# A change to a kernel

A Trainium2 kernel in raw Bass. Each change is traced through the code before it is run; then its result is given, and at the end why.

## The inputs

From the reference program:

~~~python
D_MODEL = 1024
BATCH = 1
SEQ = 256
DEPTH = 2
SSD_HEADS = 16
SSD_HEAD_DIM = 64
D_SSD = SSD_HEADS * SSD_HEAD_DIM
SSD_GROUPS = 2
SSD_STATE = 128
SSD_CONV = 4
SSD_CHUNK = 256
CONV_DIM = D_SSD + 2 * SSD_GROUPS * SSD_STATE
ATT_HEADS = 8
ATT_HEAD_DIM = 128
D_ATT = ATT_HEADS * ATT_HEAD_DIM
IDX_HEADS = 8
IDX_HEAD_DIM = 64
TOPK_MAX = 256
Q_BLOCK = 128
ROPE_THETA = 500000.0
ATT_ROPE_DIM = ATT_HEAD_DIM // 4
IDX_ROPE_DIM = IDX_HEAD_DIM // 4
D_MIX = D_SSD + D_ATT
D_FF = 2816
EPS = 1e-6
MIX_SPLITS = (D_SSD, CONV_DIM, SSD_HEADS, D_ATT, D_ATT, D_ATT,
              IDX_HEADS * IDX_HEAD_DIM, IDX_HEAD_DIM, IDX_HEADS)
SPLIT_POINTS = tuple(int(p) for p in np.cumsum(MIX_SPLITS)[:-1])
D_IN_PROJ = sum(MIX_SPLITS)
GRID_W = 64
CTX_LEN = 256
HEAD_DIM = 64
CONV_W = 512
CONV_K = 31
NA_HEADS = 8
NA_W = NA_HEADS * HEAD_DIM
NA_KH_MAX = 8
NA_KW = 16
NA_QCW = 16
NA_KCW = 32
NA_NCB = GRID_W // NA_QCW
GQA_Q_HEADS = 8
GQA_KV_HEADS = 2
N_BRANCH = 3
NEG = -1e30
def setup_inputs(seed=0):
    out = dict(first_inputs(seed))
    for name, value in second_inputs(seed + 1).items():
        if name != "x":
            out[name + "_2"] = value
    return out
def setup_inputs(seed=0):
    import zlib
    import numpy as np
    out = dict(_drawn_inputs(seed))
    spreads = {}
    factors = {'ssd_norm': 2.9,
     'norm_ffn2': 4.273,
     'final_norm': 2.768,
     'b_mod_2': 4.257,
     'norm1_g_2': 6.229,
     'norm2_g_2': 2.67,
     'conv_b_2': 8.0,
     'conv_ln_g_2': 6.093,
     'conv_ln_b_2': 8.0,
     'na_rpb_2': 8.0,
     'q_norm_g_2': 8.0,
     'k_norm_g_2': 8.0}
    for name, (base, spread) in spreads.items():
        noise = np.random.default_rng([zlib.crc32(name.encode()), seed]).standard_normal(out[name].shape)
        drawn = base * np.exp(spread * noise) if base else spread * noise
        out[name] = jnp.asarray(drawn.astype(out[name].dtype))
    for name, factor in factors.items():
        out[name] = (out[name] * factor).astype(out[name].dtype)
    return out
~~~

## The kernel

This version passes the check below. Parts that the changes do not touch are left out, as marked.

~~~python
from contextlib import ExitStack
import concourse.bass as bass
from concourse import mybir
F32 = mybir.dt.float32
F32R = mybir.dt.float32r
I32 = mybir.dt.int32
ALU = mybir.AluOpType
ACT = mybir.ActivationFunctionType
AX = mybir.AxisListType
P = 128
D = 1024
T = 256
KD = D // P
DEPTH = 2
FF = 2816
# ... lines 16 to 19 left out
SSD_H, SSD_P = 16, 64
# ... lines 21 to 25 left out
COL_Z, COL_XBC, COL_DT, COL_QKV, COL_QI, COL_KI = 0, 1024, 2560, 2576, 5648, 6160
N_KW = 72
IDX_SCALE = 64 ** -0.5
ATT_SCALE = 128 ** -0.5
# ... lines 30 to 35 left out
GRID = 64
RPB_R, RPB_C = 15, 31
# ... lines 38 to 41 left out
PC = 256
# ... lines 43 to 81 left out
    out, item, thirds = [], 0, 0
# ... lines 83 to 110 left out
MIX_ITEM = FF_IN_PIECES + FF_OUT_PIECES // 3
# ... lines 112 to 116 left out
    item, piece = MIX_ITEM + BEFORE_QKV, MIX_PIECE + BEFORE_QKV
# ... lines 118 to 143 left out
def weave(layer):
    steps = {}
    def put(slot, what, b, n, parts):
        for part in range(parts):
            steps[slot + part] = (what, b, n, part, parts)
        return slot + parts
    last = layer == DEPTH - 1
    at = -1
    for n in range(3):
        if last and n == 2:
            at = put(at, "mean", 0, 0, 1)
        at = put(at, "gate", 0, n, 2)
    at = put(at if last else at + 1, "var" if last else "mean", 0, 0, 1)
    at = put(at, "gate", 0, 3, 2)
    if not last:
        at = put(at, "var", 0, 0, 1) + 1
    for n in range(4):
        at = put(at, "branch", 0, n, 1 if last else 2)
    for n in range(4):
        at = put(at, "gate", 1, n, 2)
    for n in range(4):
        at = put(at, "branch", 1, n, 1 if last else 2)
    for n in range(4):
        at = put(at, "gate", 2, n, 2 if last and n < 3 else 4)
    return steps
WEAVES = [weave(layer) for layer in range(DEPTH)]
N_PROJ2 = sum(n for _, n in PROJ2)
def woven_items():
    items = []
    for steps in WEAVES:
        at, order = {}, []
        for slot in sorted(steps):
            what, b, n, part, parts = steps[slot]
# ... lines 177 to 191 left out
def layer2_pieces(item, layer):
    out = []
    at = 0
# ... lines 195 to 206 left out
    for half in halves_of(layer):
# ... lines 208 to 218 left out
        self.slot, self.use, self.before = slot, use, before
# ... lines 220 to 232 left out
    item = DEPTH * ITEMS1
# ... lines 234 to 248 left out
        item = item_end
    return out
PIECES = plan_pieces()
PARAMS = {}
def param_rows():
    at = 0
# ... lines 255 to 263 left out
def program(nc, g, out):
    with ExitStack() as ctx:
        address = {}
        def sb(name, cols, dt=F32):
            address[name] = -(-nc.sbuf_base // 32) * 32
            return ctx.enter_context(nc.sbuf_tensor(name, [P, cols], dt))
        def sem(name):
            return ctx.enter_context(nc.semaphore(name))
        ring = sb("ring", NW * SLOT)
        xT = sb("xT", 2 * KD * T)[:, :].rearrange("p (h c t) -> p h c t", h=2, c=KD)
        hT_flat = sb("hT", 2 * KD * T)
        hT = hT_flat[:, :].rearrange("p (h c t) -> p h c t", h=2, c=KD)
        sq_flat = sb("sq", 2 * KD * T)
        sq = sq_flat[:, :].rearrange("p (h c t) -> p h c t", h=2, c=KD)
        R = sb("R", 12288)
        Q = sb("Q", 6144)
        G = sb("G", 3584)
        A2 = sb("A2", 2048)
        gkT = sb("gkT", 512)
        bias_na = sb("bias_na", 2 * T)[:, :].rearrange("p (b j) -> p b j", b=2)
        params = sb("params", PARAM_TILES * P)
        modraw = sb("modraw", DEPTH * 96)
        ident = sb("ident", P)
        ones = sb("ones", P)
        tri = sb("tri", 2 * T)[:, :].rearrange("p (s l) -> p s l", s=2)
        caus = sb("caus", 2 * T)[:, :].rearrange("p (s l) -> p s l", s=2)
        namask = sb("namask", T)
        gain_qk = sb("gain_qk", DEPTH * 2 * HD)[:, :].rearrange("p (l k d) -> p l k d", l=DEPTH, k=2)
# ... lines 292 to 298 stand in the diff
            return G[:, 0:KD * T].rearrange("p (h c t) -> p h c t", h=1, c=KD)
        sq_sum = G[:, KD * T:KD * T + 2 * T]
        slots = [ring[:, i * SLOT:(i + 1) * SLOT] for i in range(NW)]
        def over(name, place, start, cols):
            return nc.alloc_sbuf_tensor_at(name, [P, cols], F32R, offset=address[place] + 4 * start)[:, :]
        uppers = [over("upper0", "Q", 0, SLOT), over("upper1", "sq", 0, SLOT), over("upper2", "sq", SLOT, SLOT)]
        lowers = [over(f"lower{i}", "ring", i * SLOT, SLOT) for i in range(NW)]
        h_pair = over("h_pair", "hT", 0, 2 * KD * T).rearrange("p (c e t) -> p c e t", c=KD, e=2)
# ... lines 307 to 355 left out
        def h2_low(k, first, nh, t0=0, t=T):
# ... lines 357 to 360 left out
        y2_up, y2_low = chunks_over("y2_up", "hT", 0, KD), chunks_over("y2_low", "R", 4096, KD)
# ... lines 362 to 367 left out
        stage = Q[:, 0:2048].rearrange("p (s n) -> p s n", s=2)
        ctx_stage = Q[:, 2048:4096].rearrange("p (s n) -> p s n", s=2)
        prow = Q[:, 2048:2048 + PARAM_TILES * P].rearrange("p (s n) -> p s n", s=PARAM_TILES)
        pos_int = Q[0:2, 2816:2944].bitcast(I32)
        pos_row = Q[0:2, 2944:3072]
        angle = Q[:, 3072:3072 + 256].rearrange("p (i s f) -> p i s f", i=8, s=2)
        rp_raw = Q[:, 4096:4096 + 2 * RPB_C].rearrange("p (s c) -> p s c", s=2)
# ... lines 375 to 381 stand in the diff
        top8 = take(16).rearrange("p (s k) -> p s k", s=2)
        wi = take(16).rearrange("p (s k) -> p s k", s=2)
        dcol = take(16)
        mx, nmx, rsum, rinv = [take(8).rearrange("p (b s) -> p b s", b=4) for _ in range(4)]
        gss = take(40).rearrange("p (s h) -> p s h", s=4)
        pos_col = take(2)
# ... lines 388 to 393 stand in the diff
        cos2 = trig2[:, 0:64].rearrange("p (s r f) -> p s r f", s=2, r=2)
        sin2 = trig2[:, 64:128].rearrange("p (s r f) -> p s r f", s=2, r=2)
        freq_row = angle[:, 7, 0, :]
        root = pT[1]
        psum = [ctx.enter_context(nc.psum_tensor(f"bank{i}", [P, 512], F32)) for i in range(8)]
        pair = [(psum[0], psum[1]), (psum[2], psum[3])]
        M = psum[4:8]
        rpb_scratch = nc.dram_tensor("rpb_scratch", (DEPTH * 8 * RPB_R, PADC), F32, kind="Internal").ap()
        def pcol(name, i=0, layer=None, per=0):
            at = PARAMS[name][0] + i
            if layer is None:
                return params[:, at:at + 1]
            at += layer * per
            return params[:, at:at + 1]
# ... lines 408 to 418 left out
        sq_ready, ssq_filled, root_ready = sem("sq_ready"), sem("ssq_filled"), sem("root_ready")
        h_ready, h_scaled = sem("h_ready"), sem("h_scaled")
        up_ready, low_ready, third_used = sem("up_ready"), sem("low_ready"), sem("third_used")
# ... lines 422 to 452 left out
            "lcent_ready", "lsq_ready", "lnorm_ready", "ln_ready"))
        y2_ready = sem("y2_ready")
        up2_ready, low2_ready = sem("up2_ready"), sem("low2_ready")
# ... lines 456 to 461 stand in the diff
        class Chain:
            def __init__(self, eng, sem_, base=0):
                self.eng, self.sem, self.base, self.n = eng, sem_, base, 0
# ... lines 465 to 471 left out
        def param_dmas():
            views = {"conv_w": "l k (c p) -> (l k c) p", "conv_w_2": "l k (c p) -> (l k c) p",
                     "final_norm": "(c p) -> c p", "final_g_2": "(c p) -> c p", "c_ctx_2": "(c p) -> c p"}
            cuts = []
            for name, (first, count) in PARAMS.items():
                rows_ = g[name].rearrange(views.get(name, "l (c p) -> (l c) p"), p=P)
                done = 0
                while done < count:
                    n = min(count - done, P - (first + done) % P)
                    cuts.append((name, first + done, n, rows_[done:done + n, :]))
# ... lines 482 to 487 stand in the diff
        ITEM2 = DEPTH * ITEMS1
        PIECE2 = DEPTH * PIECES1
        def pairs_of(l):
            last = l == DEPTH - 1
            u = []
            for fam in ("na", "g"):
                u += [(fam, c, qt) for c in range(4) for qt in range(2)]
                if not last:
                    u += [(fam + "c", c, 0) for c in range(4)]
            return u
        def completed(layer, i):
            what, b, n, part, parts = WEAVES[layer].get(i, (None, 0, 0, 0, 1))
            return (what if part == parts - 1 else None), b, n
        def filled(eng, item):
            eng.wait_ge(gemm_filled, (item + (FILLED_START + 1)))
        def evicted(eng, item):
            eng.wait_ge(pair_free[item % 2], (item // 2 + 2))
        def all_evicted(eng, end):
            evicted(eng, end + (-1))
            evicted(eng, end + (-2))
# ... lines 508 to 558 left out
        def _(sp):
            def rows(w, l):
                return w[l:l + 1].rearrange("a (k p) n -> p (a k) n", p=P)
            def source(name, i, l):
                if name in ("ffn1_in", "ffn2_in", "ffn_in"):
                    w = rows(g["w_ffn_in_2" if name == "ffn_in" else "w_" + name], l)
                    at = (i // 2) * PC + (i % 2) * FF
# ... lines 566 to 577 left out
                if name in ("xbc", "dt", "kw", "qidx", "qkv", "z"):
                    at, n = {"xbc": (COL_XBC, PC), "dt": (COL_DT, SSD_H), "kw": (COL_KI, N_KW), "qidx": (COL_QI, PC),
# ... lines 580 to 592 left out
                at = {"gkv": C2_GKV, "gq": C2_GQ, "nak": C2_NAK, "naq": C2_NAQ, "nav": C2_NAV,
                      "gate_a": C2_GATE, "gate_b": C2_GATE + D, "gate_c": C2_GATE + 2 * D}[name] + i * PC
                return rows(g["w_in_2"], l)[:, :, at:at + PC], KD, PC
            sp.wait_ge(params_landed, 16 * len(param_dmas()))
            sp.wait_ge(consts_landed, 16 * N_CONSTS)
            for piece in PIECES:
                src, k, cols = source(piece.name, piece.i, piece.layer)
                if piece.before is not None:
                    ended(sp, piece.before)
                dst = slots[piece.slot][:, 0:k * cols].rearrange("p (k n) -> p k n", k=k)
                if piece.name == "glu":
                    for e in range(2):
                        sp.dma_start(dst[:, :, 128 * e:128 * (e + 1)], src[:, :, e, :]).then_inc(landed[piece.slot], 16)
                    continue
                if piece.name == "branch_c":
                    for e in range(2):
# ... lines 609 to 619 stand in the diff
            pool.wait_ge(rp_zero, 1)
            pool.dma_start(rp_raw[0:120],
                           g["na_rpb_2"].rearrange("l h r c -> (l h r) c").rearrange("(s p) c -> p s c", p=120))\
                .then_inc(rp_landed, 16)
# ... lines 624 to 629 left out
            def scale_pass(f):
                for i in range(1, 4):
                    pool.wait_ge(sq_ready, 4 * f.norm + i + 1)
# ... lines 633 to 637 left out
                for q in range(KF // 2):
# ... lines 639 to 642 left out
                    pool.tensor_tensor(buf, buf, r, ALU.mult).then_inc(gate_scaled, 1)
                    pool.wait_ge(silu_ready, f.hidden(q))
                    pool.tensor_tensor(buf, buf, r, ALU.mult).then_inc(glu_scaled, 1)
# ... lines 646 to 652 left out
            for l in range(DEPTH):
                chain = Chain(pool, pool_done, l * POOL_CHAIN1)
                items = l * ITEMS1
                mix = items + MIX_ITEM
# ... lines 657 to 683 left out
            for layer in range(DEPTH):
                last = layer == DEPTH - 1
                nT = T if last else 2 * T
# ... lines 687 to 689 left out
                def load_bias(n):
# ... lines 691 to 693 left out
                    for rr in range(2):
                        first = (layer * 8 + h) * RPB_R + RPB_R // 2 - (2 * qt + rr)
# ... lines 696 to 740 left out
        def _(act):
            act.dma_start(ident[:, :], g["c_ident"]).then_inc(ident_landed, 16)
            act.dma_start(stage, g["x"].rearrange("a (s p) n -> p (a s) n", p=P)).then_inc(x_landed, 16)
            for name, first, count, src in param_dmas():
                act.dma_start(prow[first % P:first % P + count, first // P, :], src).then_inc(params_landed, 16)
# ... lines 746 to 759 left out
            for v, name in enumerate(("c_2", "c_ctx_2")):
                at = PARAMS[name][0]
                act.activation(cc[:, :, v], params[:, at:at + KD], ACT.Silu).then_inc(cc_ready, 1)
# ... lines 763 to 765 left out
            def item_done(first):
                return lambda i: evicted(act, first + i)
            def split2_up(pos):
                piece = PIECES[pos]
                has_landed(act, pos)
# ... lines 771 to 777 stand in the diff
                                   ACT.Square).then_inc(sq_ready, 1)
                if f:
                    split_up(f, (0))
                for pos_ in pieces:
                    split2_up(pos_)
                act.wait_ge(ssq_filled, (n + 1))
                act.activation(root[:, 0:nh * T], M[0][:, 0:nh * T], ACT.Sqrt, bias=eps_col, scale=1.0 / D)\
                   .then_inc(root_ready, 1)
# ... lines 786 to 794 left out
            def gained(f, i, x_done):
                x_done(i)
                act.activation(G[:, 2 * T * i:2 * T * (i + 1)].rearrange("p (c t) -> p c t", c=2),
                               xT[:, 0, 2 * i:2 * i + 2, :], ACT.Square).then_inc(sq_ready, 1)
                for c in (2 * i, 2 * i + 1):
                    act.activation(f.h[:, c, 0, :], xT[:, 0, c, :], ACT.Identity, scale=f.gain(c)).then_inc(h_up_ready, 1)
# ... lines 801 to 803 left out
            def ffn(f, shift=None):
                if not f.gain:
                    for c in range(KD):
                        act.wait_ge(h_whole_ready, ((f.n - 2 * DEPTH) * KD + (c + 1)))
                        act.activation(h_up[:, c, :], h_whole[:, c, :], ACT.Identity, bias=shift(c))\
                           .then_inc(h_up_ready, 1)
                    for p in range(1, NUP):
                        split_up(f, (p))
                for p in range(FF_IN_PIECES):
                    it, q = f.item + p, p // 2
                    filled(act, it)
                    if p % 2 == 0 and not f.gain:
                        evicted(act, it)
                        act.activation(glu[q % 3], glu[q % 3], ACT.Silu).then_inc(silu_ready, 1)
                    split_up(f, p + NUP)
                    if p == 0 and f.gain:
                        act.wait_ge(ssq_filled, f.norm + 1)
                        act.activation(root[:, 0:T], M[0][:, 0:T], ACT.Sqrt, bias=eps_col, scale=1.0 / D)\
                           .then_inc(root_ready, 1)
                    if p % 2 == 1 and f.gain:
                        act.wait_ge(gate_scaled, f.hidden(q))
                        act.activation(glu[q % 3], glu[q % 3], ACT.Silu).then_inc(silu_ready, 1)
                    if f.gain and p % 2 == 0 and q:
                        hidden_up(f, q - 1)
                    if p % 2 == 1 and not f.gain:
                        hidden_up(f, q)
                if f.gain:
                    hidden_up(f, KF // 2 - 1)
                for p in range(FF_IN_PIECES, FF_PIECES):
                    if p + NUP < FF_PIECES or f.next:
                        f.used(act, p)
                        split_ahead(f, p)
                    n, third = divmod(p - FF_IN_PIECES, 3)
                    if f.next and n and third == 0:
                        gained(f.next, n - 1, item_done(f.item + FF_IN_PIECES))
                if f.next:
                    gained(f.next, 3, item_done(f.item + FF_IN_PIECES))
            def glu_gate(it, n, nT):
                filled(act, it)
                act.activation(glu[n % 2][:, 0:nT], pair[it % 2][1][:, 0:nT], ACT.Sigmoid).then_inc(glu_ready, 1)
# ... lines 844 to 852 left out
            def exp_unit(u0, i):
                b, buf = i % 3, sm(i)
                act.wait_ge(nmx_ready, (u0 + (i + 1)))
                for r in range(2):
                    ins = act.activation(buf[:, T * r:T * (r + 1)], buf[:, T * r:T * (r + 1)], ACT.Exp,
                                         bias=nmx[:, b, r:r + 1], scale=ATT_SCALE, accum_out=rsum[:, b, r:r + 1])
                ins.then_inc(exp_ready, 1)
            def exp_pair(u0, j, kind):
                for e in range(2):
# ... lines 862 to 866 left out
                    for r in range(n_grp):
                        ins = act.activation(buf[:, r * w:(r + 1) * w], src[:, r * w:(r + 1) * w], ACT.Exp,
                                             bias=nmx[:, b, r:r + 1], scale=-1.0, accum_out=rsum[:, b, r:r + 1])
# ... lines 870 to 885 left out
            for l in range(DEPTH):
                items, poss = l * ITEMS1, l * PIECES1
                norm = l * 3
# ... lines 889 to 894 left out
                mix = items + MIX_ITEM
# ... lines 896 to 907 left out
                act.activation(dte, dte, ACT.Ln, bias=1.0).then_inc(dt_ln, 1)
# ... lines 909 to 937 left out
                for u in range(8):
# ... lines 939 to 941 left out
                    for e in range(2):
                        ins = act.activation(relu_buf[:, u % 2, T * e:T * (e + 1)], M[2 * e + u % 2][:, 0:T], ACT.Relu,
                                             scale=IDX_SCALE)
# ... lines 945 to 955 left out
                        act.activation(seg[h % 2], seg[h % 2], ACT.Exp).then_inc(decay_ready, 1)
                    take_fills("head", h - 1)
                for gr in range(2):
# ... lines 959 to 964 stand in the diff
                                   scale=2.0 / D).then_inc(yroot_ready, 1)
                for j in range(8):
                    act.wait_ge(qkT_filled, (l * 8 + (j + 1)))
# ... lines 968 to 988 left out
            n_norm = 3 * DEPTH + 1
            def shift(layer):
                for c in range(KD):
                    act.wait_ge(h_scaled, layer * KD + c + 1)
                    for hf in range(2):
                        ins = act.activation(h2_up[:, hf, c, :], h2_whole[hf][:, c, :], ACT.Identity,
                                             bias=mod[:, layer, c, hf:hf + 1])
                    ins.then_inc(h2_up_ready, 1)
            for layer in range(DEPTH):
                last = layer == DEPTH - 1
                nh, nT = (1, T) if last else (2, 2 * T)
                _, item_end = layer2_pieces(item, layer)
                def x_done(i, layer=layer, item=item):
                    if layer == 0:
# ... lines 1003 to 1009 stand in the diff
                def up_of(n, pos=pos):
                    if n < MIX2_PIECES and PIECES[pos + n].n is not None:
                        split2_up(pos + n)
                for n in range(4):
                    glu_gate(item + n, n, nT)
# ... lines 1015 to 1078 left out
                for j in range(5):
                    act.wait_ge(gT_filled, 5 * layer + j + 1)
                    if j < 4:
                        act.activation(gqT[:, j, 0:nT], M[j][:, 0:nT], ACT.Copy, scale=-HD_SCALE).then_inc(gT_ready, 1)
# ... lines 1083 to 1085 left out
                def norm_part(what):
                    it = item + WOVEN_ITEMS[layer][what, 0, 0]
                    filled(act, it)
                    func, bias, src = (ACT.Copy, 0.0, banks(it)[0][:, 0:nT]) if what == "mean" else \
                                      (ACT.Sqrt, eps_col, banks(it)[0][:, 0:nT])
                    act.activation(lroot[:, 0:nT], src, func, bias=bias, scale=1.0 / CONV2).then_inc(pair_free[it % 2], 1)
                for i in range(max(WEAVES[layer]) + 1):
# ... lines 1093 to 1113 left out
                    if what == "mean":
                        act.wait_ge(lcent_ready, layer + 1)
                        act.activation(lnsq[:, :, 0:nT], cout[:, :, 0:nT], ACT.Square).then_inc(lsq_ready, 1)
                    elif what == "var":
                        for c in range(KC2):
                            act.wait_ge(lnorm_ready, KC2 * layer + c + 1)
                            act.activation(cout[:, c, 0:nT], cout[:, c, 0:nT], ACT.Silu,
                                           bias=pcol("conv_ln_b_2", KC2 * layer + c),
                                           scale=pcol("conv_ln_g_2", KC2 * layer + c)).then_inc(ln_ready, 1)
# ... lines 1123 to 1126 left out
                for m in range(KD):
                    act.wait_ge(y2_ready, 16 * layer + 8 + m + 1)
                    act.activation(y2_up[:, m, 0:nT], y2[:, m, 0:nT], ACT.Copy).then_inc(y2_up_ready, 1)
                up_of(33)
                up_of(34)
                for half in halves_of(layer):
                    at_item, at_piece, n = ffn2_at(layer, half)
                    f = SplitFFN((n), (item + at_item), (pos + at_piece))
                    squares((n_norm), 1, item_done(f.item + (-4)), f, half)
                    n_norm += 1
# ... lines 1137 to 1143 stand in the diff
            pe.sem_inc(third_used, FILLED_START)
            for free in pair_free:
                pe.sem_inc(free, 1)
            def start_item(it):
                pe.wait_ge(pair_free[it % 2], (it // 2 + 1))
                return pair[it % 2]
# ... lines 1150 to 1160 left out
            def sum_squares(n, nh):
                for c in range(KD):
                    if c % 2 == 0:
                        pe.wait_ge(sq_ready, (n * 4 + (c // 2 + 1)))
                    mm = pe.matmul(M[0][:, 0:nh * T], ones[:, :], squares_of(nh)[:, :, c, :], start=c == 0,
                                   stop=c == KD - 1)
                mm.then_inc(ssq_filled, 1)
# ... lines 1168 to 1176 left out
            def form2_b(it, w, x, cols, n_k, nT, first=0, part=0, parts=1, before_k=None):
                bank = start_item(it) if part == 0 else pair[it % 2]
                order = [(n // n_k, n % n_k) for n in range(2 * n_k)]
                if before_k:
                    order = [(b, k) for k in range(n_k) for b in range(2)]
                per = 2 * n_k // parts
# ... lines 1183 to 1191 left out
            def form2_a(it, w, n_tiles):
                bank = start_item(it)
                up, low = w
                for s in range(n_tiles):
                    o = bank[s // 2][:, PC * (s % 2):PC * (s % 2 + 1)]
                    t0 = 128 * (s % 2)
                    for k in range(KD):
                        x_up = h2_up[:, s // 2, k, t0:t0 + 128]
                        x_low = h2_low(k, s // 2, 1, t0, 128).rearrange("p a t -> p (a t)")
                        cols = slice(k * PC, (k + 1) * PC)
# ... lines 1202 to 1207 left out
            def ffn(f, h_before):
                for p in range(FF_IN_PIECES):
                    it = f.item + p
                    bank = start_item(it)
                    pe.wait_ge(low_ready, (f.split(p) + 1))
                    up, low = f.upper(p), f.lower(p)
                    early = [(b, k) for k in range(6) for b in range(2)] if p == 0 else []
                    for b, k in early + [(b, k) for b in range(2) for k in range(KD) if (b, k) not in early]:
                        if p == 0 and b == 0:
                            pe.wait_ge(h_ready, (h_before + (k + 1)))
                        c = k * PC + 128 * b
                        mm = split_products(bank[b], up, low, slice(c, c + 128), f.h[:, k], k == 0, k == KD - 1)
                    mm.then_inc(gemm_filled, 1)
                    if p == 0 and f.gain:
                        pe.wait_ge(sq_sum_step, 3 * (f.n + 1))
                        for e in range(2):
                            mm = pe.matmul(M[0][:, 0:T], ones[:, :], sq_sum[:, T * e:T * (e + 1)], start=e == 0,
                                           stop=e == 1)
                        mm.then_inc(ssq_filled, 1)
                for p in range(FF_IN_PIECES, FF_PIECES):
                    n, third = divmod(p - FF_IN_PIECES, 3)
                    it = f.item + (FF_IN_PIECES + n)
                    bank = start_item(it) if third == 0 else pair[it % 2]
                    k0, k1 = 8 * third, min(8 * third + 8, KF)
                    if n == 0:
                        pe.wait_ge(hid_ready, (f.n * (KF // 2) + k1 // 2))
                    pe.wait_ge(low_ready, (f.split((p)) + 1))
                    up, low = f.upper(p), f.lower(p)
                    for b in range(2):
                        for k in range(k0, k1):
                            c = (k - k0) * PC + 128 * b
# ... lines 1239 to 1249 stand in the diff
                    mm.then_inc(gemm_filled, 1)
            def form_a(it, w, cols, n_tiles):
                bank = start_item(it)
                for s in range(n_tiles):
                    o = bank[s // 2][:, cols * (s % 2):cols * (s % 2 + 1)]
                    for k in range(KD):
                        mm = pe.matmul(o, hT[:, s // 2, k, 128 * (s % 2):128 * (s % 2 + 1)],
                                       w[:, k * cols:(k + 1) * cols], start=k == 0, stop=k == KD - 1)
# ... lines 1258 to 1310 left out
            for n in range(PARAM_TILES):
# ... lines 1312 to 1314 left out
                mm = pe.transpose(M[n // 4][:, 128 * (n % 4):128 * (n % 4) + rows_], prow[0:rows_, n, :],
                                  ident[0:rows_, 0:rows_])
# ... lines 1317 to 1320 left out
            pe.transpose(M[2][:, 0:2], pos_row, ident[0:2, 0:2]).then_inc(small_filled, 1)
            pe.wait_ge(cc_ready, 3)
            pe.wait_ge(mod_sum_ready, 1)
            for l in range(DEPTH):
# ... lines 1325 to 1338 stand in the diff
                def mixer_output(n, src):
                    form_b(items + (MIXO_ITEM + n), arrived(poss + (MIXO_PIECE + n)), lambda k: src[:, k, :], PC, KD, T)
                def fill(kind, i):
                    for what, n in FILLS.get((kind, i), ()):
                        it = items + FILL_ITEM[what, n]
                        if what == "qkv":
                            form_a(it, arrived(poss + FILL_PIECE[what, n]), PC, 2)
                        elif what == "mod":
                            w = arrived(poss + FILL_PIECE[what, n])
                            bank = start_item(it)[0]
                            for k in range(KD):
                                j = MOD_W * (k % 4)
                                mm = pe.matmul(bank[j:j + MOD_W, 0:PC], cc[:, k, :], w[:, k * PC:(k + 1) * PC],
# ... lines 1352 to 1467 left out
            n_norm, n_h = 3 * DEPTH + 1, 3 * DEPTH
            for layer in range(DEPTH):
                last = layer == DEPTH - 1
                nh, nT = (1, T) if last else (2, 2 * T)
                sum_squares((n_norm), 2)
                for n in range(4):
                    form2_b(item + n, split2(pos + n), h2(nh), PC, KD, nT,
                            before_k=(lambda k: pe.wait_ge(h_ready, KD * n_h + k + 1)) if n == 0 else None)
                n_norm, n_h = n_norm + 1, n_h + 1
# ... lines 1477 to 1532 left out
                def between(i):
                    what, b, n, part, parts = WEAVES[layer].get(i, (None, 0, 0, 0, 1))
# ... lines 1535 to 1554 left out
                for i in range(4):
                    form2_b(item + WOVEN_ITEMS[layer]["out", 0, i], split2(pos + 31 + i),
                            lambda k: (y2_up[:, k, 0:nT], y2_low[:, k, 0:nT]), PC, KD, nT,
                            before_k=(lambda k: pe.wait_ge(y2_split, KD * layer + k + 1)) if i == 0 else None)
                for half in halves_of(layer):
                    at_item, at_piece, n = ffn2_at(layer, half)
                    sum_squares((n_norm), 1)
                    ffn(SplitFFN((n), (item + at_item), (pos + at_piece)), (KD * n_h))
# ... lines 1563 to 1576 stand in the diff
            start(dve.memset(eps_col, EPS))
            dve.memset(cc, 0.0).then_inc(cc_zeroed, 1)
            dve.wait_ge(ident_landed, 16)
            dve.tensor_reduce(mod_sum, ident[:, :].rearrange("p (j v) -> p v j", v=MOD_W)[:, 0:2, :], AX.X, ALU.add)\
               .then_inc(mod_sum_ready, 1)
            for j in range(4):
                dve.wait_ge(x_turned, j + 1)
                dve.tensor_copy(xT[:, 0, 2 * j:2 * j + 2, :], M[j][:, :].rearrange("p (c t) -> p c t", c=2))\
# ... lines 1585 to 1592 left out
            dve.tensor_copy(pos_col, M[2][:, 0:2]).then_inc(params_ready, 1)
# ... lines 1594 to 1623 left out
            def normed(n, gain, nh, chain, dst, signal, scaled=None):
                dve.wait_ge(root_ready, (n + 1))
                chain(dve.reciprocal(root[:, 0:nh * T], root[:, 0:nh * T]))
                chain.settle()
                for c in range(KD):
                    for hf in range(nh):
                        ins = dve.scalar_tensor_tensor(out=dst[:, hf, c, :], in0=xT[:, hf, c, :],
                                                       scalar=gain(c, hf), in1=root[:, hf * T:(hf + 1) * T],
                                                       op0=ALU.mult, op1=ALU.mult)
                    ins.then_inc(signal, 1)
# ... lines 1634 to 1643 left out
            def gained_low(f, i):
                for c in (2 * i, 2 * i + 1):
                    dve.wait_ge(h_up_ready, (f.n * KD + (c + 1)))
                    dve.scalar_tensor_tensor(out=f.h[:, c, 1, :], in0=xT[:, 0, c, :], scalar=f.gain(c),
                                             in1=f.h[:, c, 0, :].bitcast(F32), op0=ALU.mult, op1=ALU.subtract)\
                       .then_inc(h_ready, 1)
# ... lines 1650 to 1653 left out
            def plain_h(f, norm_n, gain, chain, half, shift):
                split_low(f, (0))
                dve.wait_ge(root_ready, (norm_n + 1))
                chain(dve.reciprocal(root[:, 0:T], root[:, 0:T]))
                chain.settle()
                def low_part(c):
                    dve.wait_ge(h_up_ready, (f.n * KD + (c + 1)))
                    dve.scalar_tensor_tensor(out=h_low[:, c, :], in0=h_whole[:, c, :], scalar=shift(c),
                                             in1=h_up[:, c, :].bitcast(F32), op0=ALU.add, op1=ALU.subtract)\
                       .then_inc(h_ready, 1)
                for c in range(KD):
                    dve.scalar_tensor_tensor(out=h_whole[:, c, :], in0=xT[:, half, c, :],
                                             scalar=gain(c, half),
                                             in1=root[:, 0:T], op0=ALU.mult, op1=ALU.mult)\
                       .then_inc(h_whole_ready, 1)
                    if c >= 2:
                        low_part(c - 2)
                for c in range(KD - 2, KD):
# ... lines 1672 to 1678 stand in the diff
                    for b in range(2):
                        dst = glu[q % 3][:, T * b:T * (b + 1)] if p % 2 == 0 else hid_whole[:, 2 * q + b, :]
                        ins = dve.tensor_reduce(dst, pair[it % 2][b][:, :].rearrange("p (e t) -> p t e", e=2), AX.X,
# ... lines 1682 to 1685 left out
                    if p == 0 and f.gain:
                        dve.wait_ge(root_ready, f.norm + 1)
                        dve.reciprocal(root[:, 0:T], root[:, 0:T]).then_inc(r_ready, 1)
# ... lines 1689 to 1703 left out
                for p in range(FF_IN_PIECES, FF_PIECES):
                    split_ahead(f, p)
                    n, third = divmod(p - FF_IN_PIECES, 3)
                    if third == 2:
                        it = f.item + (FF_IN_PIECES + n)
                        filled(dve, it)
                        for part in range(2):
                            for b in range(2):
                                m = 2 * n + b
                                ins = dve.scalar_tensor_tensor(out=xT[:, half, m, :],
                                                               in0=pair[it % 2][b][:, T * part:T * (part + 1)],
                                                               scalar=residual_gain(m, half), in1=xT[:, half, m, :],
                                                               op0=ALU.mult, op1=ALU.add)
                            if part == 0:
# ... lines 1718 to 1723 stand in the diff
                    gained_low(f.next, 3)
            def glu_gated(it, n, nT, glu0, out_ap):
                dve.wait_ge(glu_ready, (glu0 + n + 1))
                src, gl = pair[it % 2][0][:, 0:nT], glu[n % 2][:, 0:nT]
                src, gl = [v.rearrange("p (h t) -> p h t", t=T) for v in (src, gl)]
                dve.tensor_tensor(out_ap, gl, src, ALU.mult).then_inc(pair_free[it % 2], 1)
            def residual(item, n_items, halves, gain, first=0):
                for n in range(n_items):
                    it = item + n
                    filled(dve, it)
                    for b in range(2):
                        m = 2 * (first + n) + b
                        for n_, hf in enumerate(halves):
                            ins = dve.scalar_tensor_tensor(out=xT[:, hf, m, :],
# ... lines 1738 to 1741 left out
            def mask_unit(u0, i, chain):
# ... lines 1743 to 1751 left out
                dve.tensor_scalar(nmx[:, b, :], mx[:, b, :], -ATT_SCALE, None, ALU.mult).then_inc(nmx_ready, 1)
            def mask_pair(u0, j, kind, masked, bias_n):
                for e in range(2):
# ... lines 1755 to 1766 left out
                    bias = bias_na[:, e, :].rearrange("p (r c) -> p r c", c=GRID)
                    dve.tensor_tensor(local_s, local_bank, backwards(bias), ALU.subtract).then_inc(s_masked, 1)
# ... lines 1769 to 1786 left out
            for l in range(DEPTH):
                items, poss, norm = l * ITEMS1, l * PIECES1, l * 3
# ... lines 1789 to 1797 left out
                mix = items + MIX_ITEM
# ... lines 1799 to 1830 left out
                dve.scalar_tensor_tensor(out=adt, in0=dt, scalar=-1.0, in1=head_rows(exp_a), op0=ALU.mult,
                                         op1=ALU.mult).then_inc(adt_ready, 1)
# ... lines 1833 to 1857 left out
                def gate_y(c):
                    dve.wait_ge(y_evicted, (heads + (2 * c + 2)))
                    dve.tensor_tensor(ysT[:, c, :], ysT[:, c, :], zT[:, c, :], ALU.mult).then_inc(y_gated, 1)
# ... lines 1861 to 1867 left out
                for i in range(SSD_H + 2):
                    if 1 <= i < SSD_H + 1:
# ... lines 1870 to 1876 left out
                        dve.scalar_tensor_tensor(out=mt[h % 2][:, T:384], in0=seg[h % 2][:, T:384],
                                                 scalar=dt[:, 1, h:h + 1], in1=cbm[:, h // 8, 1, 128:T],
                                                 op0=ALU.mult, op1=ALU.mult).then_inc(mt_ready, 1)
# ... lines 1880 to 1942 left out
            bias = params[:, b0:b0 + 96].rearrange("p (l c) -> p l c", l=DEPTH)
# ... lines 1944 to 1952 left out
            for layer in range(DEPTH):
                for c, name in ((8, "norm1_g_2"), (32, "norm2_g_2")):
                    at = PARAMS[name][0] + KD * layer
# ... lines 1956 to 1960 left out
            n_norm = 3 * DEPTH + 1
            for layer in range(DEPTH):
                last = layer == DEPTH - 1
                nh, nT = (1, T) if last else (2, 2 * T)
                def modded(c0, layer=layer):
                    return lambda c, hf: mod[:, layer, c0 + c, hf:hf + 1]
                for n in range(MIX2_SLOTS):
                    split2_low(dve, pos + n)
                dve.wait_ge(root_ready, n_norm + 1)
                chain(dve.reciprocal(root, root))
                chain.settle()
                def h2_low_part(c):
# ... lines 1973 to 1978 left out
                    ins.then_inc(h_ready, 1)
# ... lines 1980 to 2091 left out
                for m in range(KD):
                    dve.wait_ge(y2_up_ready, KD * layer + m + 1)
                    dve.tensor_tensor(y2_low[:, m, 0:nT], y2[:, m, 0:nT], y2_up[:, m, 0:nT].bitcast(F32),
                                      ALU.subtract).then_inc(y2_split, 1)
                for n in range(4):
                    residual(item + WOVEN_ITEMS[layer]["out", 0, n], 1, halves_of(layer), modded(16), n)
                    if n < 2:
                        low_of(33 + n)
                for half in halves_of(layer):
                    at_item, at_piece, n = ffn2_at(layer, half)
# ... lines 2102 to 2116 stand in the diff
        "conv_ln_g_2", "conv_ln_b_2", "w_conv_out_2", "na_rpb_2", "w_na_out_2", "q_norm_g_2", "k_norm_g_2",
        "w_gqa_out_2", "w_out_2", "w_ffn_in_2", "w_ffn_out_2", "final_g_2"]
def shape_constants():
    import numpy as np
# ... lines 2121 to 2123 left out
    out = {"c_ident": np.eye(P, dtype=f), "c_ones": np.ones((P, P), f)}
# ... lines 2125 to 2151 left out
~~~

## The check

Each version is built for the chip and then run in the instruction-level simulator with its race detector on. The run must end, and the outputs must be finite and agree with the reference within bounds. A version can fail by a data race, a semaphore race, a deadlock, NaN or inf, wrong values, a read of memory that it has not written, or a refusal by the build. The simulator fills memory that was never written with NaN and refuses most reads of bytes that still belong to an earlier tile. The race detector takes semaphore waits and drains, with what follows from them, as order. Queue order serves between TensorE's matmuls and transposes, except in the row-tile case below; on another engine it does not order a compute instruction's write after an earlier compute instruction's read, whatever the distance. It also counts as data races, when nothing orders them, two engines on one PSUM bank and 32-partition quadrant, reads included; two matmuls from different row tiles of one tiling mode into one bank and quadrant; and two Pool instructions in which different Q7 cores both read or both write the same 16 partitions, the cores being counted from each operand's start partition. A wait on an engine's compute instruction covers its earlier compute instructions. Most reads of SBUF or PSUM bytes last written under another tensor's name are refused, padding included.

## Change 1, to the kernel above

~~~diff
--- before.py
+++ after.py
@@ -292,7 +292,7 @@
         rows16 = sb("rows16", 6 * SSD_H)
         trig1 = sb("trig1", 4 * 16)
         trig2 = sb("trig2", 4 * 32)
-        small = sb("small", 576)
+        small = sb("small", 577)
         def squares_of(nh):
             if nh == 2:
                 return sq
@@ -375,7 +375,7 @@
         rp_pad = Q[:, 3584:3584 + 2 * PADC].rearrange("p (s n) -> p s n", s=2)
         def take(n):
             take.at += n
-            assert take.at <= 576
+            assert take.at <= 577
             return small[:, take.at - n:take.at]
         take.at = 0
         dtr, dte, dt, adt, cs = [take(32).rearrange("p (s h) -> p s h", s=2) for _ in range(5)]
@@ -388,6 +388,8 @@
         eps_col = take(1)
         cc = take(KD * MOD_W).rearrange("p (c v) -> p c v", v=MOD_W)
         mod_sum = take(2)
+        table_col = take(1)
+        out_r = pos_col
         dt_bias_r, exp_a, dskip_r = [rows16[:, 32 * i:32 * (i + 1)] for i in range(3)]
         cos1 = trig1[:, 0:32].rearrange("p (s f) -> p s f", s=2)
         sin1 = trig1[:, 32:64].rearrange("p (s f) -> p s f", s=2)
@@ -456,6 +458,7 @@
         h2_up_ready = sem("h2_up_ready")
         y2_up_ready, y2_split = sem("y2_up_ready"), sem("y2_split")
         outT_filled, out_ready, stored = sem("outT_filled"), sem("out_ready"), sem("stored")
+        out_r_ready, out_ready_act = sem("out_r_ready"), sem("out_ready_act")
         def backwards(ap):
             (step, n), rest = ap.ap[-1], [list(d) for d in ap.ap[:-1]]
             return bass.AP(ap.tensor, ap.offset + step * (n - 1), rest + [[-step, n]])
@@ -482,6 +485,7 @@
                     done += n
             return cuts
         mod = modraw[:, :].rearrange("p (l c v) -> p l c v", l=DEPTH, v=2)
+        out_rows = out.rearrange("a (s p) n -> p (a s) n", p=P)
         block = ctx.enter_context(nc.Block())
         UNITS1 = DEPTH * ATT_H
         NA_UNITS = 16
@@ -609,11 +613,10 @@
                         sp.dma_start(dst[HD * e:HD * (e + 1)], src[e]).then_inc(landed[piece.slot], 16)
                     continue
                 sp.dma_start(dst, src).then_inc(landed[piece.slot], 16)
-            out_rows = out.rearrange("a (s p) n -> p (a s) n", p=P)
             for s in range(2):
-                sp.wait_ge(out_ready, 2 * (s + 1))
-                sp.dma_start(out_rows[:, s, :], stage[:, s, :]).then_inc(stored, 16)
-            sp.wait_ge(stored, 32)
+                sp.wait_ge(out_ready, s + 1)
+                sp.dma_start(out_rows[:, s, 0:512], stage[:, s, 0:512]).then_inc(stored, 16)
+            sp.wait_ge(stored, 64)
         @block.gpsimd
         def _(pool):
             pool.memset(rp_pad[0:120, :, :], 0.0).then_inc(rp_zero, 1)
@@ -771,7 +774,10 @@
                 if piece.up_before is not None:
                     ended(act, piece.up_before)
                 act.activation(uppers2[piece.up], slots[piece.slot], ACT.Copy).then_inc(up2_ready, 1)
+            def root_table():
+                act.activation(table_col, eps_col, ACT.Sqrt)
             def squares(n, nh, x_done, f=None, half=0, pieces=()):
+                root_table()
                 for i in range(4):
                     x_done(i)
                     act.activation(squares_of(nh)[:, :, 2 * i:2 * i + 2, :], xT[:, half:half + nh, 2 * i:2 * i + 2, :],
@@ -959,6 +965,7 @@
                     act.wait_ge(y_gated, (l * KD + 4 * (gr + 1)))
                     act.activation(zT[:, 4 * gr:4 * gr + 4, :], ysT[:, 4 * gr:4 * gr + 4, :], ACT.Square)\
                        .then_inc(ysq_ready, 1)
+                root_table()
                 for gr in range(2):
                     act.wait_ge(yssq_filled, (l * 2 + (gr + 1)))
                     act.activation(root[:, T * gr:T * (gr + 1)], M[gr][:, 0:T], ACT.Sqrt, bias=eps_col,
@@ -1003,7 +1010,7 @@
                         act.wait_ge(x_ready, 16)
                         act.wait_ge(ctx_ready, i + 1)
                     else:
-                        all_evicted(act, (item))
+                        evicted(act, item - 4 + i)
                 squares((n_norm), 2, x_done, pieces=range(pos, pos + MIX2_SLOTS))
                 n_norm += 1
                 shift(layer)
@@ -1137,7 +1144,20 @@
                     ffn(f, lambda c, layer=layer, half=half: mod[:, layer, 24 + c, half:half + 1])
                 pos += len(layer2_pieces(item, layer)[0])
                 item = item_end
-            squares((n_norm), 1, item_done((item - 4)))
+            root_table()
+            for i in range(4):
+                evicted(act, item - 4 + i)
+                act.activation(squares_of(1)[:, :, 2 * i:2 * i + 2, :], xT[:, 0:1, 2 * i:2 * i + 2, :],
+                               ACT.Square).then_inc(sq_ready, 1)
+            act.wait_ge(ssq_filled, n_norm + 1)
+            act.activation(out_r, pair[item % 2][0][:, 0:2], ACT.Sqrt, bias=eps_col, scale=1.0 / D).then_inc(root_ready, 1)
+            act.wait_ge(out_r_ready, 1)
+            for s in range(2):
+                act.wait_ge(outT_filled, 2 * s + 2)
+                act.activation(stage[:, s, 512:1024], M[2 * s + 1][:, :], ACT.Identity, scale=out_r[:, s:s + 1])\
+                   .then_inc(out_ready_act, 1)
+                act.wait_ge(out_ready_act, s + 1)
+                act.dma_start(out_rows[:, s, 512:1024], stage[:, s, 512:1024]).then_inc(stored, 16)
         @block.tensor
         def _(pe):
             pe.sem_inc(gemm_filled, FILLED_START)
@@ -1239,11 +1259,15 @@
                             mm = split_products(bank[b], up, low, slice(c, c + 128), hid_pair[:, k], k == 0,
                                                 k == KF - 1)
                     mm.then_inc(gemm_filled if third == 2 else third_used, 1)
-            def form_b(it, w, rhs, cols, n_k, nT, first=0, part=0, parts=1):
+            def form_b(it, w, rhs, cols, n_k, nT, first=0, part=0, parts=1, before_k=None):
                 bank = start_item(it) if part == 0 else pair[it % 2]
                 per = 2 * n_k // parts
-                for n in range(part * per, (part + 1) * per):
-                    b, k = n // n_k, n % n_k
+                order = [(n // n_k, n % n_k) for n in range(2 * n_k)]
+                if before_k:
+                    order = [(b, k) for k in range(n_k) for b in range(2)]
+                for b, k in order[part * per:(part + 1) * per]:
+                    if before_k and b == 0:
+                        before_k(k)
                     c = k * cols + first + 128 * b
                     mm = pe.matmul(bank[b][:, 0:nT], w[:, c:c + 128], rhs(k), start=k == 0, stop=k == n_k - 1)
                 if part == parts - 1:
@@ -1325,14 +1349,14 @@
                 items, poss, norm = l * ITEMS1, l * PIECES1, l * 3
                 ffn(deferred[2 * l], norm * KD)
                 sum_squares(norm + 1, 1)
-                pe.wait_ge(h_ready, ((norm + 1) * KD + KD))
                 mix = items + MIX_ITEM
                 n = 0
                 for name, count in MIX_ORDER[:-1]:
                     for i in range(count):
                         w = arrived(poss + (MIX_PIECE + n))
                         if name in ("xbc", "z"):
-                            form_b(mix + n, w, lambda k: hT[:, 0, k, :], PC, KD, T)
+                            form_b(mix + n, w, lambda k: hT[:, 0, k, :], PC, KD, T,
+                                   before_k=(lambda k: pe.wait_ge(h_ready, (norm + 1) * KD + k + 1)) if n == 0 else None)
                         else:
                             form_a(mix + n, w, {"dt": SSD_H, "kw": N_KW}.get(name, PC), 2)
                         n += 1
@@ -1563,14 +1587,20 @@
                     n_norm, n_h = n_norm + 1, n_h + 1
                 pieces, item = layer2_pieces(item, layer)
                 pos += len(pieces)
-            sum_squares((n_norm), 1)
-            pe.wait_ge(h_ready, KD * (n_h + 1))
-            for n in range(4):
-                s, q = n // 2, n % 2
-                for c in range(4):
-                    mm = pe.transpose(M[n][:, 128 * c:128 * (c + 1)], hT[:, 0, 4 * q + c, 128 * s:128 * (s + 1)],
-                                      ident[:, :])
-                mm.then_inc(outT_filled, 1)
+            sums = start_item(item)[0]
+            for c in range(KD):
+                if c % 2 == 0:
+                    pe.wait_ge(sq_ready, n_norm * 4 + c // 2 + 1)
+                for s in range(2):
+                    mm = pe.matmul(sums[:, s:s + 1], squares_of(1)[:, 0, c, 128 * s:128 * (s + 1)], ones[:, 0:1],
+                                   start=c == 0, stop=c == KD - 1)
+                if c == KD - 1:
+                    mm.then_inc(ssq_filled, 1)
+                pe.wait_ge(h_ready, KD * n_h + c + 1)
+                q, at = c // 4, 128 * (c % 4)
+                for s in range(2):
+                    mm = pe.transpose(M[2 * s + q][:, at:at + 128], hT[:, 0, c, 128 * s:128 * (s + 1)], ident[:, :])
+            mm.then_inc(outT_filled, 4)
         @block.vector
         def _(dve):
             start = Chain(dve, dve_done)
@@ -1672,7 +1702,7 @@
                     low_part(c)
                 for p in range(1, NUP):
                     split_low(f, (p))
-            def ffn(f, residual_gain, half=0):
+            def ffn(f, residual_gain, half=0, out_gain=None):
                 for p in range(FF_IN_PIECES):
                     it, q = f.item + p, p // 2
                     filled(dve, it)
@@ -1718,6 +1748,12 @@
                                 ins.then_inc(x_half, 1)
                                 dve.wait_ge(x_half, (f.n * (FF_OUT_PIECES // 3) + (n + 1)))
                         ins.then_inc(pair_free[it % 2], 1)
+                        if out_gain:
+                            evicted(dve, it)
+                            for b in range(2):
+                                c = 2 * n + b
+                                dve.tensor_scalar(hT[:, 0, c, :], xT[:, 0, c, :], out_gain(c), None, ALU.mult)\
+                                   .then_inc(h_ready, 1)
                     if f.next and n and third == 1:
                         gained_low(f.next, n - 1)
                 if f.next:
@@ -2102,15 +2138,16 @@
                     f = SplitFFN((n), (item + at_item), (pos + at_piece))
                     plain_h(f, n_norm, modded(32), chain, half,
                             lambda c, layer=layer, half=half: mod[:, layer, 24 + c, half:half + 1])
-                    ffn(f, modded(40), half)
+                    ffn(f, modded(40), half, (lambda c: pcol("final_g_2", c)) if last else None)
                     n_norm += 1
                 pieces, item = layer2_pieces(item, layer)
                 pos += len(pieces)
-            normed((n_norm), lambda c, hf: pcol("final_g_2", c), 1, chain, hT, h_ready)
-            for n in range(4):
-                s, q = n // 2, n % 2
-                dve.wait_ge(outT_filled, n + 1)
-                dve.tensor_copy(stage[:, s, 512 * q:512 * (q + 1)], M[n][:, :]).then_inc(out_ready, 1)
+            dve.wait_ge(root_ready, n_norm + 1)
+            dve.reciprocal(out_r, out_r).then_inc(out_r_ready, 1)
+            dve.wait_ge(out_r_ready, 1)
+            for s in range(2):
+                dve.wait_ge(outT_filled, 2 * s + 1)
+                dve.tensor_scalar(stage[:, s, 0:512], M[2 * s][:, :], out_r[:, s:s + 1], None, ALU.mult).then_inc(out_ready, 1)
 _INS = ["x", "positions", "norm_ffn1", "w_ffn1_in", "w_ffn1_out", "norm_mix", "w_mix_in", "conv_w", "conv_b", "dt_bias",
         "a_log", "d_skip", "ssd_norm", "w_mix_out", "norm_ffn2", "w_ffn2_in", "w_ffn2_out", "final_norm", "c_2",
         "ctx_2", "c_ctx_2", "w_mod_2", "b_mod_2", "norm1_g_2", "norm2_g_2", "w_in_2", "conv_w_2", "conv_b_2",
~~~

### Trace

1. Hunks in order.
- `small` goes 576 to 577 columns, and the `take` assert follows.
- `table_col = take(1)` is added, with `out_r = pos_col` (2 columns).
- New semaphores are `out_r_ready` and `out_ready_act`. `out_rows` is hoisted.
- SP stores only columns 0:512 of each stage row and waits for `stored` at 64.
- ACT: `root_table()` is added in `squares`, before the yroot Sqrt, and at the end.
- ACT: the second block's `x_done` for layer 1 becomes `evicted(act, item - 4 + i)`.
- ACT: the final norm is rewritten with squares in G, a root of two columns, scaling of M[1] and M[3], and its own DMAs.
- PE: `form_b` gains `before_k`, used on the first xbc item.
- PE: the final sums go into `pair[item % 2][0]`, interleaved with transposes into M[0..3].
- DVE: `ffn` gains `out_gain`, which writes hT. The final `normed` is replaced by a reciprocal on `out_r` and scaling of M[0] and M[2].

2. `table_col`: is anything unwritten read? It is only ever written. The source is `eps_col`, written by `start(dve.memset(eps_col, EPS))`. ACT's Silu on `params` and `cc` precedes every `squares`, and it needs DVE's `params_ready` and `cc_zeroed`, both increments later than the memset. Those wait lines are left out, but the data cannot be valid without them. Repeated writes of `table_col` have a round trip from a later Square through PE's `ssq_filled` back to ACT between them. The extra column is four bytes. This is harmless.

3. `form_b` with `before_k`: for n == 0 the order is (0,0),(1,0),(0,1),(1,1)... The waits are on `h_ready` at (norm+1)*8+k+1 for k = 0..7, and the last equals the removed wait, `(norm + 1) * KD + KD`. The groups b=0 and b=1 are in different banks, so their flags are independent. Later items follow in queue order. This holds.

4. Layer 1's `x_done` in the second block. Is everything Square reads finished? Items item-4..item-1 are the four FFN output items of layer 0's last half. `evicted(item-4+i)` means DVE has written chunks 2i and 2i+1 of that half, and the other half came earlier in DVE's order. So the reads of xT are covered.

5. Are the bytes Square writes free? The call is `squares((n_norm), 2, x_done, ...)`, and `squares_of(2)` returns `sq`, of 2*8*256 = 4096 columns. Over the same bytes lie `over("upper1", "sq", 0, SLOT)` and `over("upper2", "sq", SLOT, SLOT)`, with SLOT at least KD*PC = 2048, so those two cover `sq`. The FFN matmuls take weights by `up, low = f.upper(p), f.lower(p)`. The body of `upper` is left out, but there are exactly three `uppers` and ACT's loop splits NUP ahead.

6. Run the end of layer 0's last FFN on ACT. KF = 2816/128 = 22, so there are 22 input pieces, then 12 output pieces (22..33), three per item. With NUP = 3, the last `f.used(act, p)` is at p = 30, because `p + NUP < FF_PIECES` means p + 3 < 34. So ACT knows that PE has finished piece 30, the last third of item-2. Pieces 31, 32 and 33, the thirds of item-1, fill all three uppers, and two of them lie in `sq`.

7. ACT next enters `squares`. For i=0 it waits only for item-4, which is already implied, and writes `sq[:, :, 0:2, :]`: columns 0..511 and 2048..2559, the k=0 and k=1 weights of upper1 and upper2. PE may still be reading them for item-1. For i=1 (item-3) it writes chunks 2 and 3, and for i=2 (item-2) chunks 4 and 5, equally without a wait on item-1. Only i=3 waits for item-1. The old `all_evicted(act, (item))` waited for item-1 and item-2 before i=0 and so closed this. No other wait lies between, because `root_table()` has none and `split2_up` comes after the squares. Nothing orders PE's read before ACT's write, which makes a data race.

8. Do the single-half callers suffer the same? They use `squares_of(1)` in G, clear of the uppers. That includes the new final loop, whose `evicted(act, item - 4 + i)` is therefore safe.

9. `out_gain`: DVE writes hT chunk c after `evicted(dve, it)`, which covers its own xT writes. hT also holds `h_pair`, which PE reads only in the input pieces. `hid_ready` and the filled output item come later than those reads. The count is 8 more `h_ready`, and PE waits at KD*n_h+c+1. This is consistent.

10. Final sums: for c=0 the matmul s=0 has start and writes column 0, then s=1 has start and writes column 1 of the same bank and partitions. The Trainium skill's PSUM page says that `first_mm` clears the written bits of the whole 2 KiB bank in the quadrants written. So column 0's bit is cleared. At c=1, s=0 without start overwrites rather than adds. Column 0 ends as the sum over c=1..7 only, while column 1 keeps all eight. Tokens 0..127 get a mean square short of one chunk, about an eighth, so their outputs are some 7 percent too large. On a chip these are finite wrong values.

11. The PE transposes into M use separate banks from `sums`. M[0]'s earlier ACT read came before its root, followed by the whole FFN. `outT_filled` goes straight to 4 after the last transpose, so `stage` in Q is written only after all FFN reads of upper0.

12. Stores: two DMAs from SP and two from ACT, 16 each, give 64, which matches the full-total wait. ACT waits for its own `out_ready_act` before each DMA. `out_r` passes from ACT to DVE by `root_ready`, and back by `out_r_ready`. DVE waits for its own reciprocal. No cycle appears.

13. Weighing: two faults stand. The unordered write of `sq` over PE's upper weights occurs at the start of the second block's layer 1, well before the output norm, and a detector working from semaphore order sees it on any schedule. It leans on the unprinted body of `f.upper`, though the buffer list and the look-ahead fix it nearly. The bank-wide clear in the final sums comes later. The forecast is a data race first, with wrong values as the alternative.

Verdict before the run: it fails with a data race (chance of passing: 4 in 100).

### Result

The version failed with a data race.

~~~text
RaceCondition: Single-core race (core 0)
WRITE(sq) without proper synchronization with prior op READ(upper1_50) which is DVE instruction #1815, but this WRITE is only synchronized with DVE instructions through #1809.
Prior Instruction I-22719 : DVE TensorTensor wait:S[up_ready]>=203 out=[dt.float32r@lower5_57_set:[[2048, 128], [1, 2048]]] in=[dt.float32@ring_set+10240:[[12288, 128], [1, 2048]], dt.float32@upper1_50_set:[[2048, 128], [1, 2048]]] op=AluOpType.subtract  update:S[low_ready]++1
Current Instruction I-3764 : ACT Activation wait:S[pair_free1]>=163 out=[dt.float32@sq_set:[[4096, 128], [2048, 2], [1, 512]]] in=[dt.float32@xT_set:[[4096, 128], [2048, 2], [1, 512]], 0, 1, 0] func=ActivationFunctionType.Square  update:S[sq_ready]++1
~~~

## Trying a fix

Step 7 found the early write: this is the i=0 Square into `sq`, admitted at `pair_free1` 163. The unordered reader is DVE's subtract on `upper1_50` (#1815, covered through #1809), alongside PE. Item-1 must precede all squares. Step 10's second start is mended too.

~~~diff
--- before.py
+++ after.py
@@ -1011,5 +1011,5 @@
                         act.wait_ge(ctx_ready, i + 1)
                     else:
-                        evicted(act, item - 4 + i)
+                        all_evicted(act, (item))
                 squares((n_norm), 2, x_done, pieces=range(pos, pos + MIX2_SLOTS))
                 n_norm += 1
@@ -1594,5 +1594,5 @@
                 for s in range(2):
                     mm = pe.matmul(sums[:, s:s + 1], squares_of(1)[:, 0, c, 128 * s:128 * (s + 1)], ones[:, 0:1],
-                                   start=c == 0, stop=c == KD - 1)
+                                   start=c == 0 and s == 0, stop=c == KD - 1)
                 if c == KD - 1:
                     mm.then_inc(ssq_filled, 1)
~~~

`all_evicted` awaits item-1, whose eviction follows DVE's splits and PE's last upper reads, so `sq` is free. One start clears the bank; column 1's first matmul then overwrites, and both columns sum eight chunks. No semaphore count or space total changes. The remaining risk is a race in the new output tail that the first fault hid, notably reuse of `hT`, `M` or `pos_col`; their printed waits look complete. Chance of passing: 85 in 100.

The patched version stopped with an error in the simulator.

~~~text
RuntimeError: I-19539: start=False matmul into bank0 outside an open accumulation group in that PSUM bank (none started, already stopped, or the data belongs to another group): missing start=True?
~~~

### A second try, on top of the first

The run shows the `sq` race gone, since the race message is not raised; the patch for step 10's fault fell short. I-19539 is a matmul into `bank0` with `start=False` and no open group. That matches c=7, s=1: only s=0 got a start, on column 0, and its `stop` at c=7 comes before column 1's last matmul. The written bits would have allowed it, but the simulator requires an open group for this matmul without a start. Giving column 1 its own start in the same bank would bring back the clear of column 0's bits while that sum is open. Both needs are met only by separate banks. `start_item(item)` already reserves the pair, so column s can go to `sums[s]`, each with `start=c == 0`. ACT must then read one column from each bank and signal `root_ready` after the second.

~~~diff
--- before.py
+++ after.py
@@ -1151,5 +1151,7 @@
                                ACT.Square).then_inc(sq_ready, 1)
             act.wait_ge(ssq_filled, n_norm + 1)
-            act.activation(out_r, pair[item % 2][0][:, 0:2], ACT.Sqrt, bias=eps_col, scale=1.0 / D).then_inc(root_ready, 1)
+            for s in range(2):
+                ins = act.activation(out_r[:, s:s + 1], pair[item % 2][s][:, 0:1], ACT.Sqrt, bias=eps_col, scale=1.0 / D)
+            ins.then_inc(root_ready, 1)
             act.wait_ge(out_r_ready, 1)
             for s in range(2):
@@ -1588,11 +1590,11 @@
                 pieces, item = layer2_pieces(item, layer)
                 pos += len(pieces)
-            sums = start_item(item)[0]
+            sums = start_item(item)
             for c in range(KD):
                 if c % 2 == 0:
                     pe.wait_ge(sq_ready, n_norm * 4 + c // 2 + 1)
                 for s in range(2):
-                    mm = pe.matmul(sums[:, s:s + 1], squares_of(1)[:, 0, c, 128 * s:128 * (s + 1)], ones[:, 0:1],
-                                   start=c == 0 and s == 0, stop=c == KD - 1)
+                    mm = pe.matmul(sums[s][:, 0:1], squares_of(1)[:, 0, c, 128 * s:128 * (s + 1)], ones[:, 0:1],
+                                   start=c == 0, stop=c == KD - 1)
                 if c == KD - 1:
                     mm.then_inc(ssq_filled, 1)
~~~

Each bank of the pair now holds one group, opened at c=0 and closed at c=7, so neither start touches the other's bits. The pair's `pair_free` wait covers both banks. `ssq_filled` sits on the last s=1 matmul and covers the s=0 one; `root_ready` covers both roots, and no count changes. The transposes use other banks, M[0] to M[3]. What remains is an unseen race in the final scaling or stores, which the printed waits make unlikely. Chance of passing: 88 in 100.

The patched version passed the check.

The run confirms that both patches together pass; the patched version was not run on a chip. The lines cure both faults: `all_evicted` gives up the early Squares of layer 1, and each column has its own bank. Try 2's "Both needs are met only by separate banks" is false: summing column 0 to its stop before column 1's start in one bank also meets them, as `form_a` does.

## Why change 1 failed

The first rule comes from the check's text: a wait on an engine's compute instruction covers its earlier compute instructions, not later ones. Waiting for item-4 covers that item's data in `xT`, but not the later readers of the buffers laid over `sq`. Before the change `all_evicted(act, (item))` protected them. DVE evicts item-1 after its splits of all the output pieces, and after PE's last matmuls.

The second rule has two sides. By the Trainium skill's PSUM page, a start clears the written bits of the whole bank in the quadrants written, so two sums open at once there cannot both use one. The simulator asks besides that a matmul without a start, called as here, fall in an open group. The removed call of `sum_squares` kept a single group in M[0].

A chip could be harmed by the first fault too: the engines are independent, and a Square that runs early enough would corrupt the low part or the weights.

The trace in hindsight. Steps 5 to 7 decided the first fault: the overlay of `sq`, then the look-ahead against the wait for item-4. The trace named PE's weight read; the message names DVE's split read of the same upper, let through by the same missing wait. Steps 5 and 6 leaned on left-out bodies (`f.upper`, `f.used`); the 2048-column operands in the message agree with the size assumed for SLOT.

Step 10 reasoned from the written bits. The second start was never reached, since the race came first and try 1 then removed it. Try 1's run adds that the simulator wants an open group for a matmul without a start, called as here, even where the bits would give the right sum. The patched version gives each half its own bank, so it meets both rules.

To carry over. When a wait for a whole phase is relaxed to per-chunk waits on the data read, list every buffer laid over the bytes written, and check that its last readers on each engine come before the new, earlier wait. When two sums would be open at once in one PSUM bank and quadrant, it is safe under this check to finish one before the other starts or to give each its own bank.
